# Rescheduling of the recurrence steps, the modulation column reductions in FFN1, and the mixer's gate-row broadcast around attention

A Trainium2 kernel in raw Bass, reviewed for correctness before it was run.

## The reference

~~~python
import jax, jax.numpy as jnp
from jax import lax
import numpy as np
D_MODEL = 1024
BATCH = 1
SEQ = 512
DEPTH = 1
GRID_W = 64
CTX_LEN = 256
D_MIX = D_MODEL
D_REC = D_MIX // 2
D_ATT = D_MIX - D_REC
HEAD_DIM = 64
N_ATT_HEADS = D_ATT // HEAD_DIM
N_REC_BLOCKS = 8
REC_BLOCK = D_REC // N_REC_BLOCKS
CONV_W = 4
CONV_PAD_LEFT = 2
LRU_C = 8.0
WIN_ROWS = 8
WIN_COLS = 16
D_FF = 2816
N_MOD = 9
RES_W_FFN = 0.5
EPS = 1e-6
NEG_INF = -1e30
C_RG = D_REC
C_Q = 2 * D_REC
C_K = C_Q + D_ATT
C_V = C_K + D_ATT
D_IN = C_V + D_ATT
kernel_name = "hybrid_rglru_natten_macaron_dit_layer"
def rmsnorm(x, g):
    xf = x.astype(jnp.float32)
    y = xf * lax.rsqrt(jnp.mean(xf * xf, axis=-1, keepdims=True) + EPS)
    return (y * g.astype(jnp.float32)).astype(x.dtype)
def modulated_norm(x, g, mod, idx):
    shift = mod[:, 3 * idx][:, None]
    scale = mod[:, 3 * idx + 1][:, None]
    return rmsnorm(x, g) * (1.0 + scale) + shift
def gated_residual(x, y, g, mod, idx, res_w):
    gate = mod[:, 3 * idx + 2][:, None]
    return x + res_w * gate * rmsnorm(y, g)
def sublayer(x, mod, idx, g_pre, g_post, fn, res_w):
    return gated_residual(x, fn(modulated_norm(x, g_pre, mod, idx)), g_post, mod, idx, res_w)
def swiglu(h, w_gu, w_down):
    g, u = jnp.split(h @ w_gu, 2, axis=-1)
    return (jax.nn.silu(g) * u) @ w_down
def centred_dwconv(x, w, b):
    y = lax.conv_general_dilated(
        x, w[:, None, :], window_strides=(1,),
        padding=[(CONV_PAD_LEFT, CONV_W - 1 - CONV_PAD_LEFT)],
        dimension_numbers=("NWC", "WIO", "NWC"), feature_group_count=x.shape[-1])
    return y + b
def linear_scan(a, u, h0, reverse):
    def combine(left, right):
        a_l, b_l = left
        a_r, b_r = right
        return a_l * a_r, a_r * b_l + b_r
    a_cum, b_cum = lax.associative_scan(combine, (a, u), reverse=reverse, axis=1)
    return a_cum * h0[:, None] + b_cum
def rglru_direction(x, wa, ba, wx, bx, lam, h0, reverse):
    b, t, _ = x.shape
    xb = x.reshape(b, t, N_REC_BLOCKS, REC_BLOCK)
    gate_a = jnp.einsum("btnc,ncd->btnd", xb, wa).reshape(b, t, D_REC) + ba
    gate_x = jnp.einsum("btnc,ncd->btnd", xb, wx).reshape(b, t, D_REC) + bx
    log_a = LRU_C * jax.nn.sigmoid(gate_a.astype(jnp.float32)) * jax.nn.log_sigmoid(lam.astype(jnp.float32))
    u = jnp.sqrt(-jnp.expm1(2.0 * log_a)) * jax.nn.sigmoid(gate_x.astype(jnp.float32)) * x.astype(jnp.float32)
    h = linear_scan(jnp.exp(log_a), u, h0, reverse)
    final = h[:, 0] if reverse else h[:, -1]
    return h, final
def rglru_group(xr, xr_ctx, conv_w, conv_b, wa, ba, wx, bx, lam, need_ctx_out):
    xl = centred_dwconv(xr, conv_w, conv_b)
    xc = centred_dwconv(xr_ctx, conv_w, conv_b)
    h0 = jnp.zeros((xc.shape[0], D_REC), jnp.float32)
    ys_lat, ys_ctx = [], []
    for d, rev in enumerate((False, True)):
        hc, h_fin = rglru_direction(xc, wa[d], ba[d], wx[d], bx[d], lam[d], h0, rev)
        hl, _ = rglru_direction(xl, wa[d], ba[d], wx[d], bx[d], lam[d], h_fin, rev)
        ys_lat.append(hl)
        ys_ctx.append(hc)
    y_lat = (ys_lat[0] + ys_lat[1]).astype(xr.dtype)
    y_ctx = (ys_ctx[0] + ys_ctx[1]).astype(xr.dtype) if need_ctx_out else None
    return y_lat, y_ctx
def neighbourhood_attention(q, k, v, k_ctx, v_ctx, rpb):
    b, l = q.shape[:2]
    rows = l // GRID_W
    win_r = min(WIN_ROWS, rows)
    scale = HEAD_DIM ** -0.5
    def to_grid(t):
        return t.reshape(b, rows, GRID_W, N_ATT_HEADS, HEAD_DIM).transpose(0, 3, 1, 2, 4)
    qg, kg, vg = to_grid(q), to_grid(k), to_grid(v)
    col = np.arange(GRID_W)
    col_start = np.clip(col - WIN_COLS // 2, 0, GRID_W - WIN_COLS)
    col_valid = (col[None, :] >= col_start[:, None]) & (col[None, :] < col_start[:, None] + WIN_COLS)
    col_off = np.clip(col[None, :] - col[:, None] + WIN_COLS - 1, 0, 2 * WIN_COLS - 2)
    rpb_cols = rpb.astype(jnp.float32)[:, :, col_off]
    def one_row(args):
        r, q_row = args
        start = jnp.clip(r - win_r // 2, 0, rows - win_r)
        k_band = lax.dynamic_slice_in_dim(kg, start, win_r, axis=2)
        v_band = lax.dynamic_slice_in_dim(vg, start, win_r, axis=2)
        s_loc = jnp.einsum("bhqd,bhjkd->bhqjk", q_row, k_band).astype(jnp.float32) * scale
        row_off = start + jnp.arange(win_r) - r + WIN_ROWS - 1
        bias = jnp.take(rpb_cols, row_off, axis=1).transpose(0, 2, 1, 3)
        s_loc = jnp.where(col_valid[:, None, :], s_loc + bias, NEG_INF)
        s_ctx = jnp.einsum("bhqd,bhkd->bhqk", q_row, k_ctx).astype(jnp.float32) * scale
        s = jnp.concatenate([s_loc.reshape(b, N_ATT_HEADS, GRID_W, win_r * GRID_W), s_ctx], axis=-1)
        p = jax.nn.softmax(s, axis=-1)
        p_loc = p[..., :win_r * GRID_W].reshape(b, N_ATT_HEADS, GRID_W, win_r, GRID_W).astype(v.dtype)
        p_ctx = p[..., win_r * GRID_W:].astype(v.dtype)
        return (jnp.einsum("bhqjk,bhjkd->bhqd", p_loc, v_band)
                + jnp.einsum("bhqk,bhkd->bhqd", p_ctx, v_ctx))
    out = lax.map(one_row, (jnp.arange(rows), qg.transpose(2, 0, 1, 3, 4)))
    return out.transpose(1, 0, 3, 2, 4).reshape(b, l, D_ATT)
def context_attention(q_ctx, k_ctx, v_ctx):
    s = jnp.einsum("bhqd,bhkd->bhqk", q_ctx, k_ctx).astype(jnp.float32) * HEAD_DIM ** -0.5
    p = jax.nn.softmax(s, axis=-1).astype(v_ctx.dtype)
    o = jnp.einsum("bhqk,bhkd->bhqd", p, v_ctx)
    b, _, t, _ = o.shape
    return o.transpose(0, 2, 1, 3).reshape(b, t, D_ATT)
def split_heads(t):
    return t.reshape(t.shape[0], t.shape[1], N_ATT_HEADS, HEAD_DIM)
def mixer(h, hc, w_in, w_out, conv_w, conv_b, wa, ba, wx, bx, lam, rpb, need_ctx_out):
    p = h @ w_in
    xr, gr, q, k, v = p[..., :C_RG], p[..., C_RG:C_Q], p[..., C_Q:C_K], p[..., C_K:C_V], p[..., C_V:]
    xr_ctx = hc @ w_in[:, :C_RG]
    kv_ctx = hc @ w_in[:, C_K:]
    k_ctx = split_heads(kv_ctx[..., :D_ATT]).transpose(0, 2, 1, 3)
    v_ctx = split_heads(kv_ctx[..., D_ATT:]).transpose(0, 2, 1, 3)
    y_rec, y_rec_ctx = rglru_group(xr, xr_ctx, conv_w, conv_b, wa, ba, wx, bx, lam, need_ctx_out)
    y_att = neighbourhood_attention(split_heads(q), split_heads(k), split_heads(v), k_ctx, v_ctx, rpb)
    y = jnp.concatenate([y_rec * jax.nn.gelu(gr), y_att], axis=-1) @ w_out
    if not need_ctx_out:
        return y, None
    g_ctx = hc @ w_in[:, C_RG:C_Q]
    q_ctx = split_heads(hc @ w_in[:, C_Q:C_K]).transpose(0, 2, 1, 3)
    y_att_ctx = context_attention(q_ctx, k_ctx, v_ctx)
    yc = jnp.concatenate([y_rec_ctx * jax.nn.gelu(g_ctx), y_att_ctx], axis=-1) @ w_out
    return y, yc
def setup_inputs(seed: int = 0) -> dict:
    key = jax.random.key(seed)
    ks = jax.random.split(key, 24)
    nrm = jax.random.normal
    f32 = jnp.float32
    lam_u = jax.random.uniform(ks[20], (DEPTH, 2, D_REC), f32, 0.9, 0.999)
    a0 = lam_u ** (1.0 / LRU_C)
    return {
        "x": nrm(ks[0], (BATCH, SEQ, D_MODEL), f32),
        "c": nrm(ks[1], (BATCH, D_MODEL), f32),
        "ctx": nrm(ks[2], (BATCH, CTX_LEN, D_MODEL), f32),
        "c_ctx": nrm(ks[3], (D_MODEL,), f32),
        "w_mod": nrm(ks[4], (DEPTH, D_MODEL, N_MOD * D_MODEL), f32) * D_MODEL ** -0.5,
        "b_mod": nrm(ks[5], (DEPTH, N_MOD * D_MODEL), f32) * 0.02,
        "norm_pre": 1.0 + 0.05 * nrm(ks[6], (DEPTH, 3, D_MODEL), f32),
        "norm_post": 1.0 + 0.05 * nrm(ks[7], (DEPTH, 3, D_MODEL), f32),
        "ffn1_w_gu": nrm(ks[8], (DEPTH, D_MODEL, 2 * D_FF), f32) * D_MODEL ** -0.5,
        "ffn1_w_down": nrm(ks[9], (DEPTH, D_FF, D_MODEL), f32) * D_FF ** -0.5,
        "ffn2_w_gu": nrm(ks[10], (DEPTH, D_MODEL, 2 * D_FF), f32) * D_MODEL ** -0.5,
        "ffn2_w_down": nrm(ks[11], (DEPTH, D_FF, D_MODEL), f32) * D_FF ** -0.5,
        "w_in": nrm(ks[12], (DEPTH, D_MODEL, D_IN), f32) * D_MODEL ** -0.5,
        "w_out": nrm(ks[13], (DEPTH, D_MIX, D_MODEL), f32) * D_MIX ** -0.5,
        "conv_w": nrm(ks[14], (DEPTH, CONV_W, D_REC), f32) * CONV_W ** -0.5,
        "conv_b": nrm(ks[15], (DEPTH, D_REC), f32) * 0.02,
        "lru_wa": nrm(ks[16], (DEPTH, 2, N_REC_BLOCKS, REC_BLOCK, REC_BLOCK), f32) * REC_BLOCK ** -0.5,
        "lru_ba": nrm(ks[17], (DEPTH, 2, D_REC), f32) * 0.02,
        "lru_wx": nrm(ks[18], (DEPTH, 2, N_REC_BLOCKS, REC_BLOCK, REC_BLOCK), f32) * REC_BLOCK ** -0.5,
        "lru_bx": nrm(ks[19], (DEPTH, 2, D_REC), f32) * 0.02,
        "lru_lambda": jnp.log(a0) - jnp.log1p(-a0),
        "na_rpb": nrm(ks[21], (DEPTH, N_ATT_HEADS, 2 * WIN_ROWS - 1, 2 * WIN_COLS - 1), f32) * 0.1,
    }
def reference(x, c, ctx, c_ctx, w_mod, b_mod, norm_pre, norm_post, ffn1_w_gu, ffn1_w_down,
              ffn2_w_gu, ffn2_w_down, w_in, w_out, conv_w, conv_b, lru_wa, lru_ba, lru_wx,
              lru_bx, lru_lambda, na_rpb):
    b = x.shape[0]
    xc = ctx
    for l in range(DEPTH):
        last = l == DEPTH - 1
        mod = (jax.nn.silu(c) @ w_mod[l] + b_mod[l]).reshape(b, N_MOD, D_MODEL)
        mod_c = (jax.nn.silu(c_ctx)[None] @ w_mod[l] + b_mod[l]).reshape(1, N_MOD, D_MODEL)
        ffn1 = lambda h: swiglu(h, ffn1_w_gu[l], ffn1_w_down[l])
        ffn2 = lambda h: swiglu(h, ffn2_w_gu[l], ffn2_w_down[l])
        x = sublayer(x, mod, 0, norm_pre[l, 0], norm_post[l, 0], ffn1, RES_W_FFN)
        xc = sublayer(xc, mod_c, 0, norm_pre[l, 0], norm_post[l, 0], ffn1, RES_W_FFN)
        h = modulated_norm(x, norm_pre[l, 1], mod, 1)
        hc = modulated_norm(xc, norm_pre[l, 1], mod_c, 1)
        y, yc = mixer(h, hc, w_in[l], w_out[l], conv_w[l], conv_b[l], lru_wa[l], lru_ba[l],
                      lru_wx[l], lru_bx[l], lru_lambda[l], na_rpb[l], need_ctx_out=not last)
        x = gated_residual(x, y, norm_post[l, 1], mod, 1, 1.0)
        if not last:
            xc = gated_residual(xc, yc, norm_post[l, 1], mod_c, 1, 1.0)
        x = sublayer(x, mod, 2, norm_pre[l, 2], norm_post[l, 2], ffn2, RES_W_FFN)
        if not last:
            xc = sublayer(xc, mod_c, 2, norm_pre[l, 2], norm_post[l, 2], ffn2, RES_W_FFN)
    return x
_drawn_inputs = setup_inputs
def setup_inputs(seed=0):
    import zlib
    import numpy as np
    out = dict(_drawn_inputs(seed))
    spreads = {}
    factors = {'conv_b': 3.67, 'lru_ba': 49.223, 'lru_bx': 8.0, 'na_rpb': 50.909}
    for name, (base, spread) in spreads.items():
        noise = np.random.default_rng([zlib.crc32(name.encode()), seed]).standard_normal(out[name].shape)
        drawn = base * np.exp(spread * noise) if base else spread * noise
        out[name] = __import__('jax').numpy.asarray(drawn.astype(out[name].dtype))
    for name, factor in factors.items():
        out[name] = (out[name] * factor).astype(out[name].dtype)
    return out
~~~

## The kernel before

This version passed the check below.

Parts that the change does not touch are left out, as marked.

~~~python
from contextlib import ExitStack
import concourse.bass as bass
from concourse import mybir
F32 = mybir.dt.float32
F32R = mybir.dt.float32r
ALU = mybir.AluOpType
ACT = mybir.ActivationFunctionType
AX_X = mybir.AxisListType.X
P = 128
D = 1024
KC = D // P
HALF_D = D // 2
LAT, CTX = 512, 256
TOK = LAT + CTX
NLT, NCT = LAT // P, CTX // P
NTT = NLT + NCT
FF = 2816
FC = FF // P
PAIRS = FC // 2 - 1
REC = 512
RC = REC // P
GRID_W, ROWS = 64, 8
NH, DH = 8, 64
HPAIRS = NH // 2
QCOLS = 16
KCOLS = 32
NBLK = GRID_W // QCOLS
KSTART = [0, 8, 24, 32]
LOCK = ROWS * KCOLS
UNITS = 2 * NBLK
RPB_R, RPB_C = 15, 31
NEG = -1e30
EPS = 1e-6
LRU_C = 8.0
SLOTS = 6
PADW = 776
SCANW = 772
HSW = SCANW // 2
CTX0 = LAT + 3
R_C, R_CC, R_BMOD, R_PRE, N_R1 = 0, 8, 16, 88, 112
R_POST, R_CW, R_CB, R_BA, R_BX, R_LAM, N_R2 = 0, 24, 40, 44, 52, 60, 68
NM01 = 2 * KC
M01 = (2, 3, 0, 1, 4, 5) + (4, 5, 0, 1) * 2 + (4, 5)
B1, A1, D1 = (2, 3), (0, 1), (4, 5)
MIX = (2, 3, 0, 1, 4, 5) * 3 + (0, 1) + (2, 3, 0, 1, 4, 5, 2, 3)
B2, A2, D2 = (0, 1), (4, 5), (2, 3)
N_XKVQ, N_IN, N_OUT = 16, 20, 8
T_OUT = N_IN
N_MIX = T_OUT + N_OUT
MOD_GROUPS = 8
MOD_CHUNKS = 7 * KC // MOD_GROUPS
MOD_COLS = MOD_CHUNKS * P
GROUPS = [0, 3, 4, 2, 1]
REC_STEP = {1: 0, 2: 1, 4: 2, 5: 3, 7: 4, 8: 5, 10: 6, 11: 7}
def slot_uses():
    u = [0] * SLOTS
    for s in M01:
        u[s] += 1
    ffn1 = list(u)
    for s in B1 + A1 + D1:
        u[s] += FC // 2
    mix = list(u)
    for s in MIX:
        u[s] += 1
    return ffn1, mix, u
U_FFN1, U_MIX, U_FFN2 = slot_uses()
RAW = U_FFN1
def mix_use(n):
    return MIX[n], U_MIX[MIX[n]] + MIX[:n].count(MIX[n])
def known(v):
    return isinstance(v, int)
def build(nc, x, c, ctx_in, c_ctx, w_mod, b_mod, norm_pre, norm_post, w_gu1, w_dn1, w_gu2, w_dn2,
          w_in, w_out, conv_w, conv_b, lru_wa, lru_ba, lru_wx, lru_bx, lru_lambda, rpb, out):
    x_t = x.rearrange("b (t p) d -> (b t) p d", p=P)
    ctx_t = ctx_in.rearrange("b (t p) d -> (b t) p d", p=P)
    out_t = out.rearrange("b (t p) d -> (b t) p d", p=P)
    def row_blocks(w):
        return w.rearrange("l (k p) n -> (l k) p n", p=P)
    def col_range(w):
        return w.rearrange("l (k p) n -> p (l k) n", p=P)
    rpb_rows = nc.dram_tensor("rpb_rows", (ROWS, NH, ROWS, GRID_W), F32, kind="Internal").ap()
    rpb_full = nc.dram_tensor("rpb_full", (3, P, NH, LOCK), F32, kind="Internal").ap()
    with ExitStack() as ctx:
        base = 16512
        ctx.enter_context(nc.sbuf_tensor("fence", [P, (229344 - base) // 4], F32))
        def at(name, off, shape, dt=F32):
            return nc.alloc_sbuf_tensor_at(name, shape, dt, offset=base + off)
        YX_O = 0
        HH_O = YX_O + 4 * NTT * D
        HL_O = HH_O + 4 * KC * TOK
        W_O = HL_O + 4 * KC * TOK
        M_O = W_O + 3 * SLOTS * 4 * D
        S_O = M_O + 62656
        YX = at("YX", YX_O, [P, NTT, D])
        HH = at("HH", HH_O, [P, KC, TOK], F32R)
        HL = at("HL", HL_O, [P, KC, TOK], F32R)
        WR = at("WR", W_O, [P, SLOTS, D])
        WH = at("WH", W_O + SLOTS * 4 * D, [P, SLOTS, D], F32R)
        WL = at("WL", W_O + 2 * SLOTS * 4 * D, [P, SLOTS, D], F32R)
        R1 = at("R1", M_O, [P, P])
        R2 = at("R2", M_O + 512, [P, P])
        ZERO = at("ZERO", M_O + 1024, [P, 256])
        LT = at("LT", M_O + 2048, [P, 6, 8])
        AH = at("AH", M_O, [P, 2, TOK], F32R)
        AL = at("AL", M_O + 6144, [P, 2, TOK], F32R)
        SG = at("SG", M_O + 12288, [P, 2, TOK])
        H32 = at("H32", M_O + 6144, [P, 4, TOK])
        JUNK = at("JUNK", M_O + 12288, [P, D])
        MROW = at("MROW", M_O + 47104, [P, 2 * D])
        MRAW = at("MRAW", M_O + 18432, [P, 2, 2, MOD_COLS])
        MACC = at("MACC", M_O + 32768, [P, 2, MOD_COLS])
        MH = at("MH", M_O + 39936, [P, 2, MOD_COLS], F32R)
        ML = at("ML", M_O + 47104, [P, 2, MOD_COLS], F32R)
        DIAG = at("DIAG", M_O + 18432, [P, 2, KC, P])
        XST = at("XST", M_O + 30720, [P, 2, D])
        GROW = at("GROW", M_O + 38912, [P, 2, D])
        YG = at("YG", M_O + 47104, [P, 2, D])
        DG = at("DG", M_O + 55296, [P, NTT, P])
        ONES = at("ONES", M_O + 59392, [P, P])
        Y2 = at("Y2", M_O + 18432, [P, NLT, D])
        DIAG2 = at("DIAG2", M_O + 55296, [P, 1, KC, P])
        XR = at("XR", M_O, [P, RC, PADW])
        T = at("T", M_O + 12416, [P, 3, SCANW])
        Q = at("Q", M_O + 21696, [P, HPAIRS, LAT])
        K = at("K", M_O + 29888, [P, HPAIRS, TOK])
        V = at("V", M_O + 42176, [P, HPAIRS, TOK])
        GR = at("GR", M_O + 54464, [P, RC, LAT])
        XC = at("XC", M_O + 54464, [P, SCANW])
        T3 = at("T3", M_O + 54464 + 3104, [P, SCANW])
        GW = at("GW", YX_O + 4 * NLT * D, [P, 2, 2, RC, P])
        HHf = at("HHf", HH_O, [P, KC, TOK])
        HLf = at("HLf", HL_O, [P, KC, TOK])
        VCL = at("VCL", W_O + 2 * 4 * D, [P, 2, LAT], F32R)
# ... lines 134 to 142 left out
        BIASM = HLf[:, 2:6, 0:LAT]
        YR6 = at("YR6", M_O + 42176, [P, 6, LAT], F32R)
        YR7 = [at(f"YR7_{j}", HL_O + 4 * TOK * (6 + j), [P, LAT], F32R) for j in range(2)]
        YRH = [YR6[:, j, :] for j in range(4)]
        YRL = [YR6[:, 4, :], YR6[:, 5, :], YR7[0][:, :], YR7[1][:, :]]
        YAH = at("YAH", M_O, [P, HPAIRS, LAT], F32R)
        YAL = at("YAL", M_O + 54464, [P, HPAIRS, LAT], F32R)
        GROW5T = at("GROW5T", M_O + 54464 + 4096, [P, D])
        GROW5 = at("GROW5", M_O + 8192, [P, D])
        DIAG5 = at("DIAG5", M_O + 12416, [P, 1, KC, P])
        PR = at("PR", M_O + 12416, [P, 2, LOCK + CTX])
        PTH = WH[:, 0:2, :].rearrange("p s (a n) -> p (s a) n", a=2)
        PTL = WL[:, 0:2, :].rearrange("p s (a n) -> p (s a) n", a=2)
        JUNK5 = at("JUNK5", M_O + 16512, [P, D])
        ONES5 = at("ONES5", M_O + 20608, [P, P])
        MASK = at("MASK", M_O + 21120, [P, 3, KCOLS])
        qk_at = [W_O + 4 * 4 * D, W_O]
        QH = [at(f"QH{e}", qk_at[e], [P, LAT], F32R) for e in range(2)]
        QL = [at(f"QL{e}", qk_at[e] + 2048, [P, LAT], F32R) for e in range(2)]
        KH = [at(f"KH{e}", qk_at[e] + 4096, [P, TOK], F32R) for e in range(2)]
        KL = [at(f"KL{e}", YX_O + 4 * NLT * D + 3072 * e, [P, TOK], F32R) for e in range(2)]
# ... lines 164 to 174 left out
        IDENT = small("IDENT", [P, P])
        MOD = small("MOD", [P, 72, 2])
        C1 = small("C1", [P, N_R1])
        C2 = small("C2", [P, N_R2])
        CS = small("CS", [P, KC, 2])
        APRE = small("APRE", [P, KC, 2])
        GCOL = small("GCOL", [P, KC, 2])
        LOGC = small("LOGC", [P, 8])
        SS = small("SS", [P, 32])
        MS = small("MS", [P, 8])
        RS = small("RS", [P, 32])
        MHALF = small("MHALF", [P, 1])
        ONESR = small("ONESR", [P, 2], F32R)
        NMX = small("NMX", [P, UNITS])
        DEN = small("DEN", [P, UNITS])
        RDEN = small("RDEN", [P, UNITS])
        PS = ctx.enter_context(nc.psum_tensor("PS", [P, 8, 512], F32))
        def sem(name):
            return ctx.enter_context(nc.semaphore(name))
# ... lines 194 to 202 left out
        c_turned, rows_turned, c1_made, c2_made, cs_made, lam_abs, lam_exp, logc_made = (sem(n) for n in (
            "c_turned", "rows_turned", "c1_made", "c2_made", "cs_made", "lam_abs", "lam_exp", "logc_made"))
        mrow_act, mrow_dve, mod01_turned, mod01_made, a_made, mod_own, mod_hi, mod_lo, mod_red, mod_made = (
            sem(n) for n in ("mrow_act", "mrow_dve", "mod01_turned", "mod01_made", "a_made", "mod_own", "mod_hi",
                             "mod_lo", "mod_red", "mod_made"))
        sq_pre, sq_post, rstd_pre, rstd_post, pool_own, dve_own = (sem(n) for n in (
            "sq_pre", "sq_post", "rstd_pre", "rstd_post", "pool_own", "dve_own"))
# ... lines 210 to 224 left out
        PRE_T, POST_T = [NTT, NTT, NLT], [NTT, NLT, NLT]
        PRE_C, POST_C = [0, 12, 22], [6, 18, 26]
        PRE_N, POST_N = [0, NTT, 2 * NTT], [0, NTT, NTT + NLT]
# ... lines 228 to 242 left out
        NU = HPAIRS * UNITS
# ... lines 244 to 249 left out
        def _(sp):
# ... lines 251 to 270 left out
            def ffn_loads(n, w_gu, w_dn, uses, B, A, Dn):
# ... lines 272 to 288 left out
                if n == 0:
                    mod_load(0, 0)
                    mod_load(0, 1)
                def pair(i, last, mod=False, next_mod=False):
                    if not last:
                        up(B, i + 2, i * 2 + 4)
# ... lines 295 to 300 left out
                    elif n == 0:
                        mix_load(2)
                        mix_load(3)
                    if mod:
                        for q in (2, 3):
                            sp.wait_ge(mod_own, i * 16 + 4 * q - 4)
                            mod_load(i, q)
                        if next_mod:
                            for q in (0, 1):
                                sp.wait_ge(mod_own, i * 16 + 4 * q + 12)
                                mod_load(i + 1, q)
                    if mod:
                        spread_bias(i)
                first = MOD_GROUPS if n == 0 else 0
# ... lines 315 to 332 left out
            ffn_loads(0, w_gu1, w_dn1, U_FFN1, B1, A1, D1)
            sp.wait_ge(mod_red, MOD_GROUPS)
            for t in range(NTT):
                if t >= 2:
# ... lines 337 to 368 left out
        def _(act):
            def make_hi(s, u):
                act.wait_ge(landed[s], u * 16 + 16)
                if not (known(u) and u == 0):
                    act.wait_ge(used[s], u)
                nc.scalar.activation(WH[:, s, :], WR[:, s, :], ACT.Copy).then_inc(hi_made[s], 1)
# ... lines 375 to 397 left out
            def ffn(n, uses, B, A, Dn):
                ntok, nj, cb, yb = ffn_counts(n)
                nh = len(token_halves(ntok))
                def silu(r, cnt, bank):
                    g = (A, B)[r][0]
                    act.wait_ge(used[g], cnt + uses[g] - cb)
                    if not (known(cnt) and cnt == 1):
                        act.wait_ge(a_lo[r], cnt - 1)
                    nc.scalar.activation(SG[:, r, 0:ntok].rearrange("p (h w) -> p h w", h=nh),
# ... lines 407 to 410 left out
                def tiles(slots, use):
                    for s in slots:
                        make_hi(s, uses[s] + use)
                def pair(i, whole, mod=False):
                    silu(1, i + cb + 2, 0)
                    if whole:
# ... lines 417 to 419 left out
                    tiles(Dn, i + 1)
                    if mod:
                        act.wait_ge(mod_own, i * 16 + 16)
                        nc.scalar.activation(MH[:, :, :], MACC[:, :, :], ACT.Copy).then_inc(mod_hi, 1)
# ... lines 424 to 439 left out
                if n == 1:
                    pair(PAIRS - 1, False)
            def grow_out(n, dsts):
                act.wait_ge(grow_ps, n + 1)
                for dst, bank in dsts:
                    ins = nc.scalar.activation(dst.rearrange("p (a n) -> p a n", a=2), PS[:, bank:bank + 2, :], ACT.Copy)
                ins.then_inc(grow_made, 1)
            def post_squares(n):
                for t in range(POST_T[n] + (n < 2)):
                    if t < POST_T[n]:
# ... lines 450 to 455 left out
                        square(src, JUNK5[:, :] if n == 1 else JUNK[:, :], POST_C[n] + t, sq_post)
                    if n < 2 and t >= 1:
                        act.wait_ge(resid, POST_N[n] + t)
                        square(YX[:, t - 1, :], JUNK5[:, :] if n == 1 else JUNK[:, :], PRE_C[n + 1] + t - 1, sq_pre)
# ... lines 460 to 500 left out
            ffn(0, U_FFN1, B1, A1, D1)
            grow_out(0, [(GROW[:, 0, :], 0), (GROW[:, 1, :], 2)])
            post_squares(0)
            for t in (4, 5):
# ... lines 505 to 509 left out
                if r:
                    act.wait_ge(scanned, r)
                nc.scalar.activation(T[:, 0, :].rearrange("p (h w) -> p h w", h=2), PS[:, 4:6, 0:HSW],
                                     ACT.Sigmoid, bias=C2[:, R_BA + j:R_BA + j + 1]).then_inc(r_sig, 1)
                nc.scalar.activation(T[:, 1, :].rearrange("p (h w) -> p h w", h=2), PS[:, 6:8, 0:HSW],
                                     ACT.Sigmoid, bias=C2[:, R_BX + j:R_BX + j + 1]).then_inc(x_sig, 1)
                act.wait_ge(r_sig, r + 1)
                nc.scalar.activation(T[:, 2, :], T[:, 0, :], ACT.Exp, scale=LOGC[:, j:j + 1])
                nc.scalar.activation(T3[:, :], T[:, 0, :], ACT.Tanh, scale=LOGC[:, j:j + 1]).then_inc(r_at, 1)
                act.wait_ge(om_made, r + 1)
                nc.scalar.activation(T[:, 0, :], T[:, 0, :], ACT.Sqrt, scale=-1.0).then_inc(root, 1)
            t_hi = 6
            act.wait_ge(logc_made, 1)
            for n in range(N_IN):
                while t_hi <= n + 6 and t_hi < T_OUT + 2:
                    make_hi(*mix_use(t_hi))
                    t_hi += 1
                if n in REC_STEP:
                    rec_unit(REC_STEP[n])
                if n >= N_XKVQ:
                    if n == N_XKVQ:
                        act.wait_ge(scanned, 2 * RC)
                    s, u = mix_use(n)
                    act.wait_ge(used[s], u + 1)
                    nc.scalar.activation(GR[:, n - N_XKVQ, :], PS[:, 2 * (n % 2), :], ACT.Gelu_apprx_tanh).then_inc(gelu_out, 1)
            for j in range(10):
                act.wait_ge(vt, j + 1)
                nc.scalar.activation(v_hi(j, slice(0, LAT)), PS[:, j % 4, :], ACT.Copy).then_inc(vt_hi, 1)
            for j in range(RC):
                act.wait_ge(yr_f, j + 1)
                nc.scalar.activation(YRH[j], XR[:, j, 2:2 + LAT], ACT.Copy).then_inc(yr_hi, 1)
            grow_out(1, [(GROW5T[:, :], 6)])
            def exponentials(u):
                act.wait_ge(maxed, u + 1)
                if u >= 2:
                    act.wait_ge(pt_ps, u - 1)
                c0 = u % UNITS
                nc.scalar.activation(PR[:, u % 2, :], PS[:, u % 2, :], ACT.Exp, bias=NMX[:, c0:c0 + 1],
                                     accum_out=DEN[:, c0:c0 + 1]).then_inc(exps, 1)
            def probabilities(u):
                act.wait_ge(exps, u + 1)
                act.wait_ge(inverted, u + 1)
                c0 = u % UNITS
                nc.scalar.activation(PR[:, u % 2, :], PR[:, u % 2, :], ACT.Copy, scale=RDEN[:, c0:c0 + 1]).then_inc(p_made, 1)
            def transposed_hi(u):
                act.wait_ge(pt_ps, u + 1)
                if u >= 4:
                    act.wait_ge(pv, u // 2 - 1)
                nc.scalar.activation(PTH[:, u % 4, :], PS[:, 2 + u % 2, :], ACT.Copy).then_inc(pt_hi, 1)
            def output_hi(p):
                act.wait_ge(pv, NBLK * (p + 1))
                act.wait_ge(yr_lo, RC)
                for h in range(2):
                    ph = slice(DH * h, DH * h + DH)
                    ins = nc.scalar.activation(by_tokens(YAH, ph, p), heads_out(4 + 2 * (p % 2), ph, h), ACT.Copy)
                ins.then_inc(ya_hi, 1)
            exponentials(0)
            for u in range(NU):
                if u:
                    transposed_hi(u - 1)
                probabilities(u)
                if u + 1 < NU:
                    exponentials(u + 1)
                if u % UNITS == 3 and u > UNITS:
                    output_hi(u // UNITS - 1)
            transposed_hi(NU - 1)
            output_hi(HPAIRS - 1)
            act.wait_ge(pv, NU // 2)
            for t in range(T_OUT + 2, N_MIX):
                make_hi(*mix_use(t))
            post_squares(1)
            for s in B2 + A2:
                make_hi(s, U_FFN2[s])
            h_full(2)
            ffn(1, U_FFN2, B2, A2, D2)
            grow_out(2, [(GROW[:, 0, :], 0)])
            post_squares(2)
        @block.gpsimd
        def _(pool):
            own = [0]
            def after_own(ins):
                own[0] += 1
                ins.then_inc(pool_own, 1)
                pool.wait_ge(pool_own, own[0])
            def make_lo(s, u):
                pool.wait_ge(hi_made[s], u - RAW[s] + 1)
                nc.gpsimd.tensor_tensor(WL[:, s, :], WR[:, s, :], WH[:, s, :].bitcast(F32),
                                        ALU.subtract).then_inc(lo_made[s], 1)
            def rstd(col, t, ready, cnt, done):
                pool.wait_ge(ready, cnt)
                after_own(nc.gpsimd.tensor_scalar(MS[:, t:t + 1], SS[:, col:col + 1], EPS, None, ALU.add))
                nc.gpsimd.tensor_tensor(RS[:, col:col + 1], MS[:, t:t + 1], MHALF[:, :], ALU.pow).then_inc(done, 1)
            def diagonal_pre(n, t):
                rstd(PRE_C[n] + t, t, sq_pre, PRE_N[n] + t + 1, rstd_pre)
                pool.wait_ge(rstd_pre, PRE_N[n] + t + 1)
# ... lines 605 to 624 left out
            def post(n):
                for t in range(POST_T[n] + 1):
                    if n != 1 and t < POST_T[n] and t % 2 == 0:
                        pool.wait_ge(ysum, t + 1 + (NTT if n == 2 else 0))
                        if t == 0:
# ... lines 630 to 634 left out
                    if t < POST_T[n]:
                        rstd(POST_C[n] + t, t, sq_post, POST_N[n] + t + 1, rstd_post)
                    if n < 2 and t >= 1:
                        diagonal_pre(n + 1, t - 1)
            nc.gpsimd.memset(ZERO[:, :], 0.0).then_inc(zero_set, 1)
# ... lines 640 to 669 left out
            pool.wait_ge(scanned, 2 * RC)
            nc.gpsimd.memset(ONES5[:, :], 1.0).then_inc(ones_set, 1)
            after_own(nc.gpsimd.memset(MASK[:, :, :], 0.0))
            def window(v, x0, n, base_, step, cm):
# ... lines 674 to 713 left out
            pool.wait_ge(grow_made, 2)
            nc.gpsimd.tensor_copy(GROW5[:, :], GROW5T[:, :]).then_inc(grow5_made, 1)
            for p in range(2, HPAIRS):
                heads(p)
# ... lines 718 to 728 left out
        def _(pe):
            def turn(n, chunks):
# ... lines 731 to 739 left out
                for k in early:
                    if n == 1 and k == 2:
                        pe.wait_ge(ysum, NTT)
                    if n == 2:
# ... lines 744 to 751 left out
            def project(s, halves, banks, wait_k=None):
                ins = None
                for k in range(KC):
# ... lines 755 to 759 left out
                    for w, h, first, last in ((wh, HH, True, False), (wh, HL, False, False), (wl, HH, False, True)):
                        for (j, sl, n), bank in zip(halves, banks):
                            ins = nc.tensor.matmul(PS[:, bank, 0:n], w, h[:, k, sl], start=(k == 0 and first),
                                                   stop=(k == KC - 1 and last))
                return ins
            def three(out_ps, lh, ll, rh, rl, first, last):
# ... lines 766 to 768 left out
            def ffn(n, uses, B, A, Dn):
# ... lines 770 to 772 left out
                def up(r, use, bank, wait_k=None):
                    slots = (A, B)[r]
                    for g, s in enumerate(slots):
                        pe.wait_ge(lo_made[s], uses[s] - RAW[s] + use + 1)
                        if g == 1 and r == 0 and not (known(use) and use == 0):
                            pe.wait_ge(y_added, (use - 1) * nj + ab + nj)
                        bk = bank + 2 * g
                        project(s, halves, [bk, bk + 1], wait_k if g == 0 else None).then_inc(used[s], 1)
                        if g == 0 and r == 0 and not (known(use) and use == 0):
                            release_down((use - 1) * nj + yb + nj)
                def release_down(y_count):
# ... lines 784 to 788 left out
                    col = slice(half * HALF_D, half * HALF_D + HALF_D)
                    for q, r in ((0, 1), (1, 0)):
                        s = Dn[q]
                        ins = three(PS[:, bank, :], AH[:, r, tk], AL[:, r, tk], WH[:, s, col], WL[:, s, col],
                                    q == 0, q == 1)
                        if j == nj - 1:
                            if q == 0:
                                ins.then_inc(used[s], 1)
                    return ins
                pe.wait_ge(h_32, n * 2 * KC + KC)
                up(1, 0, 0, wait_k=2 * n * KC)
                up(0, 0, 4)
                if n == 0:
                    pe.wait_ge(onesr_set, 1)
                def pair(i, mod):
                    pe.wait_ge(au_made[1], i + cb + 1)
                    up(1, i + 1, 0)
                    for q in range(2):
                        pe.wait_ge(lo_made[Dn[q]], i + uses[Dn[q]] - RAW[Dn[q]] + 1)
                    for r in range(2):
                        pe.wait_ge(a_lo[r], i + cb + 1)
                    def reduce_mod(chunks):
                        for m in chunks:
                            for r in range(2):
                                c0 = 4 * m + 2 * r
                                nc.tensor.matmul(PS[:, 7, c0:c0 + 2], MH[:, r, m * P:m * P + P], ONESR[:, :],
                                                 start=True, stop=False)
                                ins = nc.tensor.matmul(PS[:, 7, c0:c0 + 2], ML[:, r, m * P:m * P + P], ONESR[:, :],
                                                       start=False, stop=True)
                        return ins
                    for j in range(nj):
                        if mod and j == 3:
                            pe.wait_ge(mod_made, i)
                        if j >= 4:
                            pe.wait_ge(y_added, i * nj + ab + j - 3)
                        down_unit(j, i, 4 + j % 4).then_inc(y_ready, 1)
                        if mod and j < 3:
                            if j == 0:
                                pe.wait_ge(mod_lo, i)
                            ins = reduce_mod(range((0, 3, 5)[j], (3, 5, MOD_CHUNKS)[j]))
                            if j == 2:
                                ins.then_inc(mod_red, 1)
                    pe.wait_ge(y_added, i * nj + ab + nj - 2)
                    up(0, i + 1, 4)
                if n == 0:
                    pair(0, False)
                    with pe.Fori(1, MOD_GROUPS + 1, 1) as i:
                        pair(i, True)
                with pe.Fori(MOD_GROUPS + 1 if n == 0 else 0, PAIRS, 1) as i:
                    pair(i, False)
                pe.wait_ge(au_made[1], cb + PAIRS + 1)
                grow(2 * n, 2 if n == 0 else 1, 0, ONES, DIAG if n == 0 else DIAG2, (1, 3)[n])
                for q in range(2):
                    pe.wait_ge(lo_made[Dn[q]], uses[Dn[q]] - RAW[Dn[q]] + PAIRS + 1)
                for r in range(2):
                    pe.wait_ge(a_lo[r], cb + PAIRS + 1)
                for j in range(nj):
                    if j >= 4 and j % 2 == 0:
                        pe.wait_ge(ysum, n * NTT + j // 2 - 1)
                    down_unit(j, PAIRS, 4 + j % 4).then_inc(y_ready, 1)
                release_down(yb + nj * (PAIRS + 1))
            def grow(n, streams, bank, ones, diag, ones_count):
                pe.wait_ge(ones_set, ones_count)
                pe.wait_ge(diag_made, n + 1)
                for g in range(streams):
                    for k in range(KC):
                        b = bank + 2 * g + k // 4
                        ins = nc.tensor.matmul(PS[:, b, (k % 4) * P:(k % 4) * P + P], ones[:, :],
                                               diag[:, g, k, :], start=True, stop=True)
                ins.then_inc(grow_ps, 1)
            pe.wait_ge(ident_set, 1)
            pe.wait_ge(c_in, 32)
            nc.tensor.transpose(PS[:, 3, 0:2 * KC], R1[0:2 * KC, :], IDENT[0:2 * KC, 0:2 * KC]).then_inc(c_turned, 1)
# ... lines 862 to 889 left out
            for n in range(N_IN):
# ... lines 891 to 894 left out
                elif n >= N_XKVQ + 2:
                    pe.wait_ge(gelu_out, n - N_XKVQ - 1)
                b = 2 * (n % 2)
                ins = project(s, both if n < 12 else [lat], [b, b + 1], wait_k=KC if n == 0 else None)
                ins.then_inc(used[s], 1)
                if n in REC_STEP:
                    r = REC_STEP[n]
                    cc, d = r // 2, r % 2
                    pe.wait_ge(xc_made, cc + 1)
                    if r == 0:
                        pe.wait_ge(gw_in, 64)
                    else:
                        pe.wait_ge(x_sig, r)
                    for g in range(2):
                        for h in range(2):
                            ins = nc.tensor.matmul(PS[:, 4 + 2 * g + h, 0:HSW], GW[:, g, d, cc, :],
                                                   XC[:, HSW * h:HSW * h + HSW], start=True, stop=True)
                    ins.then_inc(gates, 1)
            pe.wait_ge(gelu_out, N_IN - N_XKVQ)
            for j in range(10):
                if j >= 4:
                    pe.wait_ge(vt_lo, j - 3)
                for t in range(HPAIRS):
                    if j < 8:
                        k0 = ROWS * KSTART[j // 2] + P * (j % 2)
                        src = V[:, t, k0:k0 + P]
                    else:
                        src = V[:, t, LAT + (j - 8) * P:LAT + (j - 7) * P]
                    ins = nc.tensor.transpose(PS[:, j % 4, t * P:t * P + P], src, IDENT[:, :])
                ins.then_inc(vt, 1)
            pe.wait_ge(x_sig, 2 * RC)
            grow(1, 1, 6, ONES5, DIAG5, 2)
            pe.wait_ge(x_sig, 2 * RC)
            pe.wait_ge(vt_lo, 10)
            def score(u):
                p, b, h = u // UNITS, u % UNITS // 2, u % 2
                ph = slice(DH * h, DH * h + DH)
                if u % UNITS == 0:
                    pe.wait_ge(qk_made, p + 1)
                if u >= 2:
                    pe.wait_ge(exps, u - 1)
                q, e = slice(b * P, b * P + P), p % 2
                for dst, keys in ((0, slice(ROWS * KSTART[b], ROWS * KSTART[b] + LOCK)), (LOCK, slice(LAT, TOK))):
                    n = keys.stop - keys.start
                    ins = three(PS[:, u % 2, dst:dst + n], QH[e][ph, q], QL[e][ph, q], KH[e][ph, keys],
                                KL[e][ph, keys], True, True)
                ins.then_inc(scores, 1)
            def weighted_sums(blk):
                p, b = blk // NBLK, blk % NBLK
                pe.wait_ge(pt_lo, 2 * blk + 2)
                if b == 0 and p == 1:
                    pe.wait_ge(grow_made, 2)
                if b == 0 and p >= 2:
                    pe.wait_ge(ya_lo, p - 1)
                bank, col = 4 + 2 * (p % 2) + b // 2, 2 * P * (b % 2)
                r0 = 2 * (blk % 2)
                for j in range(4):
                    r = 2 * b + j if j < 2 else 6 + j
                    feats, k = slice(p * P, p * P + P), slice(j * P, j * P + P)
                    ins = three(PS[:, bank, col:col + 2 * P], v_hi(r, feats), v_lo(r, feats), PTH[:, r0:r0 + 2, k],
                                PTL[:, r0:r0 + 2, k], j == 0, j == 3)
                ins.then_inc(pv, 1)
            score(0)
            score(1)
            for u in range(NU):
                if u + 2 < NU:
                    score(u + 2)
                pe.wait_ge(p_made, u + 1)
                if u >= 2:
                    pe.wait_ge(pt_lo, u - 1)
                for j in range(4):
                    ins = nc.tensor.transpose(PS[:, 2 + u % 2, j * P:j * P + P], PR[:, u % 2, j * P:j * P + P],
                                              IDENT[:, :])
                ins.then_inc(pt_ps, 1)
                if u % 2 == 1 and u >= 3:
                    weighted_sums(u // 2 - 1)
            weighted_sums(NU // 2 - 1)
            pe.wait_ge(yr_lo, RC)
            for k in range(4):
                s, u = mix_use(T_OUT + k)
                pe.wait_ge(lo_made[s], u - RAW[s] + 1)
                for j in range(8):
                    t, half = j // 2, j % 2
                    if k == 0 and j == 2:
                        pe.wait_ge(pt_lo, NU)
                    if k == 0 and j in (4, 6):
                        pe.wait_ge(ya_lo, HPAIRS - 1 + (j - 4) // 2)
                    tk = slice(t * P, t * P + P)
                    col = slice(half * HALF_D, half * HALF_D + HALF_D)
                    ins = three(PS[:, j, :], YRH[k][:, tk], YRL[k][:, tk], WH[:, s, col], WL[:, s, col], k == 0, False)
                ins.then_inc(used[s], 1)
            for t in range(NLT):
                tk = slice(t * P, t * P + P)
                for half in range(2):
                    col = slice(half * HALF_D, half * HALF_D + HALF_D)
                    for k in range(4):
                        s, u = mix_use(T_OUT + 4 + k)
                        if t == 0 and half == 0:
                            pe.wait_ge(lo_made[s], u - RAW[s] + 1)
                        ins = three(PS[:, 2 * t + half, :], YAH[:, k, tk], YAL[:, k, tk], WH[:, s, col], WL[:, s, col],
# ... lines 995 to 1002 left out
        def _(dve):
# ... lines 1004 to 1031 left out
            def ffn(n, uses, B, A):
# ... lines 1033 to 1046 left out
                def mod_products(i, blocks):
                    for k in blocks:
                        if k % 2 == 0:
                            dve.wait_ge(mod_in[(k // 2) % 2], i * 32 + 16 * (k // 4) + 16)
                        for r in range(2):
# ... lines 1052 to 1059 left out
                            ins.then_inc(mod_own, 1)
                def pair(i, mod=False, reduced=False, last=False):
                    if mod:
                        mod_products(i, range(KC // 2))
                    def finish_mod():
                        dve.wait_ge(mod_red, i)
                        cols = bass.ds(i * MOD_CHUNKS + 16 - MOD_CHUNKS, MOD_CHUNKS)
                        bm = C1[:, bass.ds(i * MOD_CHUNKS + 16 + R_BMOD - MOD_CHUNKS, MOD_CHUNKS)]
                        nc.vector.tensor_tensor(MOD[:, cols, :],
                                                PS[:, 7, 0:4 * MOD_CHUNKS].rearrange("p (m r a) -> p m r a", r=2, a=2)[:, :, :, 0],
                                                bm.unsqueeze(2).broadcast_to([P, MOD_CHUNKS, 2]), ALU.add).then_inc(mod_made, 1)
                    for j in range(nj):
                        dve.wait_ge(y_ready, i * nj + yb + j + 1)
                        y = y_acc(n, j // 2)[:, HALF_D * (j % 2):HALF_D * (j % 2) + HALF_D]
                        nc.vector.tensor_tensor(y, y, PS[:, 4 + j % 4, :], ALU.add).then_inc(y_added, 1)
                        if reduced and j == 1:
                            finish_mod()
                    times_u(1, i + cb + 2, 2)
                    if mod:
                        mod_products(i, range(KC // 2, KC))
                        dve.wait_ge(mod_hi, i + 1)
                        nc.vector.tensor_tensor(ML[:, :, :], MACC[:, :, :], MH[:, :, :].bitcast(F32),
                                                ALU.subtract).then_inc(mod_lo, 1)
                        dve.wait_ge(mod_lo, i + 1)
                    if last:
                        dve.wait_ge(mod_made, MOD_GROUPS)
# ... lines 1086 to 1088 left out
                if n == 0:
                    pair(0, mod=True)
                    with dve.Fori(1, MOD_GROUPS, 1) as i:
                        pair(i, mod=True, reduced=True)
                    pair(MOD_GROUPS, reduced=True)
                    pair(PAIRS - 1, last=True)
# ... lines 1095 to 1240 left out
            for n in range(N_XKVQ):
                project_out(n)
                if n == 0:
                    conv(0)
                if n in REC_STEP:
                    r = REC_STEP[n]
                    rec_unit(r)
                    if r % 2 == 1 and r < 7:
                        conv(r // 2 + 1)
            diagonal(1, 1, DIAG5, 1.0)
            dve.wait_ge(h_32, 2 * KC)
            a_columns(2)
# ... lines 1253 to 1294 left out
            for u in range(NU):
# ... lines 1296 to 1298 left out
                if u:
                    transposed_lo(u - 1)
                if u % UNITS == 4 and u > UNITS:
                    output_lo(u // UNITS - 1)
            transposed_lo(NU - 1)
# ... lines 1304 to 1309 left out
_INS = ["x", "c", "ctx", "c_ctx", "w_mod", "b_mod", "norm_pre", "norm_post", "ffn1_w_gu", "ffn1_w_down", "ffn2_w_gu",
        "ffn2_w_down", "w_in", "w_out", "conv_w", "conv_b", "lru_wa", "lru_ba", "lru_wx", "lru_bx", "lru_lambda",
        "na_rpb"]
def kernel(**inputs):
# ... lines 1314 to 1319 left out
    for name in _INS:
        a = _np.ascontiguousarray(inputs[name])
        arrays[f"in_{name}"] = a
        args.append(nc.dram_tensor(f"in_{name}", a.shape, _mybir.dt.from_np(a.dtype), kind="ExternalInput").ap())
    args.append(nc.dram_tensor("out_dram", (1, LAT, D), _mybir.dt.float32, kind="ExternalOutput").ap())
# ... lines 1325 to 1328 left out
~~~

## The change

The change removes idle time from the tensor engine in three places. The RG-LRU steps start earlier among the mixer projections. In FFN1 the modulation reductions run ahead of the first three down-projection units, so their result is ready before bank 7 is wanted. The mixer's gate-row broadcast is issued behind the first two attention score units, and ScalarE evacuates it after the attention pipeline has filled.

~~~diff
--- before.py
+++ after.py
@@ -50,9 +50,9 @@
 MOD_GROUPS = 8
 MOD_CHUNKS = 7 * KC // MOD_GROUPS
 MOD_COLS = MOD_CHUNKS * P
 GROUPS = [0, 3, 4, 2, 1]
-REC_STEP = {1: 0, 2: 1, 4: 2, 5: 3, 7: 4, 8: 5, 10: 6, 11: 7}
+REC_STEP = {1: 0, 2: 1, 3: 2, 5: 3, 6: 4, 7: 5, 9: 6, 10: 7}
 def slot_uses():
     u = [0] * SLOTS
     for s in M01:
         u[s] += 1
@@ -537,9 +537,8 @@
                 nc.scalar.activation(v_hi(j, slice(0, LAT)), PS[:, j % 4, :], ACT.Copy).then_inc(vt_hi, 1)
             for j in range(RC):
                 act.wait_ge(yr_f, j + 1)
                 nc.scalar.activation(YRH[j], XR[:, j, 2:2 + LAT], ACT.Copy).then_inc(yr_hi, 1)
-            grow_out(1, [(GROW5T[:, :], 6)])
             def exponentials(u):
                 act.wait_ge(maxed, u + 1)
                 if u >= 2:
                     act.wait_ge(pt_ps, u - 1)
@@ -569,8 +568,10 @@
                     transposed_hi(u - 1)
                 probabilities(u)
                 if u + 1 < NU:
                     exponentials(u + 1)
+                if u == 2:
+                    grow_out(1, [(GROW5T[:, :], 6)])
                 if u % UNITS == 3 and u > UNITS:
                     output_hi(u // UNITS - 1)
             transposed_hi(NU - 1)
             output_hi(HPAIRS - 1)
@@ -816,19 +817,19 @@
                                 ins = nc.tensor.matmul(PS[:, 7, c0:c0 + 2], ML[:, r, m * P:m * P + P], ONESR[:, :],
                                                        start=False, stop=True)
                         return ins
                     for j in range(nj):
+                        if mod and j == 0:
+                            pe.wait_ge(mod_lo, i)
+                        if mod and j < 3:
+                            ins = reduce_mod(range((0, 2, 5)[j], (2, 5, MOD_CHUNKS)[j]))
+                            if j == 2:
+                                ins.then_inc(mod_red, 1)
                         if mod and j == 3:
                             pe.wait_ge(mod_made, i)
                         if j >= 4:
                             pe.wait_ge(y_added, i * nj + ab + j - 3)
                         down_unit(j, i, 4 + j % 4).then_inc(y_ready, 1)
-                        if mod and j < 3:
-                            if j == 0:
-                                pe.wait_ge(mod_lo, i)
-                            ins = reduce_mod(range((0, 3, 5)[j], (3, 5, MOD_CHUNKS)[j]))
-                            if j == 2:
-                                ins.then_inc(mod_red, 1)
                     pe.wait_ge(y_added, i * nj + ab + nj - 2)
                     up(0, i + 1, 4)
                 if n == 0:
                     pair(0, False)
@@ -922,9 +923,8 @@
                         src = V[:, t, LAT + (j - 8) * P:LAT + (j - 7) * P]
                     ins = nc.tensor.transpose(PS[:, j % 4, t * P:t * P + P], src, IDENT[:, :])
                 ins.then_inc(vt, 1)
             pe.wait_ge(x_sig, 2 * RC)
-            grow(1, 1, 6, ONES5, DIAG5, 2)
             pe.wait_ge(x_sig, 2 * RC)
             pe.wait_ge(vt_lo, 10)
             def score(u):
                 p, b, h = u // UNITS, u % UNITS // 2, u % 2
@@ -955,8 +955,9 @@
                                 PTL[:, r0:r0 + 2, k], j == 0, j == 3)
                 ins.then_inc(pv, 1)
             score(0)
             score(1)
+            grow(1, 1, 6, ONES5, DIAG5, 2)
             for u in range(NU):
                 if u + 2 < NU:
                     score(u + 2)
                 pe.wait_ge(p_made, u + 1)
~~~

## The check

The check is the build for the chip, then a run in the instruction-level simulator with its race detector on. The run must end, and the outputs must be finite and agree with the reference within bounds. The ways it can end:

A. it passes
B. a data race: two accesses to the same memory (SBUF, PSUM or DRAM) that nothing orders, a PSUM bank conflict among them
C. a semaphore race: a wait that different increments can meet, or an increment or clear that is not ordered with a wait and can change what the wait sees
D. deadlock or hang: instructions wait on each other for ever, whether the build finds the cycle, the simulator stops, or the run times out
E. NaN or inf turns up in an output or on the way
F. wrong values: finite, but they differ from the reference by more than the check allows
G. a read of memory that was never written or still holds another tile's data, or an access out of bounds
H. the build refuses the kernel: no space, an operand or instruction that the hardware rules do not allow, or a check of the builder such as low-precision accumulation
I. the chip stops the program with an error

## The review, before the run

**Gate-row broadcast (`grow(1, 1, 6, ONES5, DIAG5, 2)`), the riskiest move.** Its PSUM side holds.
- Banks 6 and 7 were last read by the second sigmoid of `rec_unit`. `pe.wait_ge(x_sig, 2 * RC)` still stands before the broadcast.
- Scores use banks 0 and 1, transposes use 2 and 3, and pair 0 outputs use 4 and 5.
- Pair 1 takes banks 6 and 7 behind `pe.wait_ge(grow_made, 2)`, at u = 11. ScalarE supplies that count at u = 2.

The SBUF side does not hold. `DIAG5 = at("DIAG5", M_O + 12416, [P, 1, KC, P])` is 8·128·4 = 4096 bytes per partition. `PR = at("PR", M_O + 12416, [P, 2, LOCK + CTX])` is 2·512·4 = 4096 bytes. The two are the same bytes, M_O+12416 to M_O+16512. `grow` reads DIAG5 on TensorE, and `exponentials(u)` writes `PR[:, u % 2, :]` on ScalarE.

Before the change two things ordered them. PE ran `grow` ahead of `score(0)`, so `scores` (and through it `maxed`) implied that `grow` was over. ScalarE also ran `grow_out(1, ...)`, with its wait `grow_ps >= 2`, before `exponentials(0)`.

Both orderings are now gone. `score(0)` increments `scores` before `grow` is issued, and `score(1)` also precedes it. ScalarE calls `exponentials(0)` through `exponentials(3)` before its `grow_ps` wait at u = 2. For u = 0 and 1, `exponentials` waits only on `maxed`, because the `pt_ps` wait starts at u = 2.

So `exponentials(0)` may write PR[:, 0], which is DIAG5 chunks 0–3, while the broadcast has yet to read it. `exponentials(1)` does the same to chunks 4–7. PE's first wait on `exps` comes in `score(2)`, after `grow`, and orders nothing useful here. A favourable simulated timing would not create an ordering. The only way out would be an unrelated `grow_ps` wait in the omitted VectorE lines before `maxed`, which nothing suggests.

ONES5 at M_O+20608 lies clear of PR. GROW5T overlaps GR chunks 2 and 3, but `grow_out` still follows the `yr_f` waits. GROW5T also overlaps YAL pairs 2 and 3, which are written much later.

**Deadlock through the later `grow_made`.** Pool waits for 2 before copying to GROW5, and only then runs `heads(2)` onward. ScalarE reaches u = 2 using pair 0 only, so no cycle is visible.

**FFN1 reductions.**
- `reduce_mod` writes bank 7, last read as half of the r = 0 up projection. `pe.wait_ge(a_lo[r], i + cb + 1)` precedes it for both r, and `a_lo` follows the product that read the bank.
- The ranges 0–2, 2–5 and 5–7 cover all seven chunks.
- `mod_lo` i comes from VectorE's trip i−1, which needs no `y_ready` from trip i. Moving that wait ahead of `down_unit(0)` therefore closes no cycle.
- VectorE's `finish_mod` follows y units 0 and 1. Both are issued before or independently of its `mod_red`.
- `down_unit(3)` still waits for `mod_made` before it takes bank 7. Each count runs 1 to 8, as before.
- Each start/stop pair stays adjacent, so clearing the bank's written-bits loses no partial sum.

**REC_STEP.**
- Steps 0–7 now sit at n = 1, 2, 3, 5, 6, 7, 9, 10, still in order and below 16.
- `conv(1)`, `conv(2)` and `conv(3)` run at n = 2, 5, 7. Their XR chunks come from projections 1, 2 and 3.
- Gates for r = 2, 4, 6 at n = 3, 6, 9 need those convs, all at an earlier n.
- T is guarded by `scanned >= r`, the gate banks by `x_sig >= r`, and GR by `scanned >= 2 * RC`. None depends on n.

**Numerics, shapes and dtypes.** The arithmetic and the operands are unchanged.

**Least trust:** PR against DIAG5 after `score(0)`.

Chances: A 4%, B 88%, C 1%, D 2%, E 1%, F 3%, G 1%, H 0%, I 0%.

Forecast: B

## The result

The version failed with a data race.

~~~text
RaceCondition: Single-core race (core 0)
WRITE(PR_97) without proper synchronization with prior op READ(DIAG5_96) which is PE instruction #4144, but this WRITE is only synchronized with PE instructions through #4137.
Prior Instruction I-4410 :  PE Matmult wait:S[diag_made]>=2 out=[dt.float32@PS_set+3072:[[4096, 128], [1, 128]]] in=[dt.float32@DIAG5_96_set:[[1024, 128], [1, 128]], dt.float32@ONES5_99_set:[[128, 128], [1, 128]]] start_tensor_calc=True stop_tensor_calc=True tile_size=(128, 128) tile_position=(0, 0) 
Current Instruction I-1024 : ACT Activation wait:S[maxed]>=1 out=[dt.float32@PR_97_set:[[1024, 128], [1, 512]], dt.float32@DEN_125_set:[[8, 128], [1, 1]]] in=[dt.float32@PS_set:[[4096, 128], [1, 512]], dt.float32@NMX_124_set:[[8, 128], [1, 1]], 1, 0] func=ActivationFunctionType.Exp  update:S[exps]++1
~~~

## The repair

A later version passed the same check. Against the failing version:

~~~diff
--- before.py
+++ after.py
@@ -143,19 +143,19 @@
         BIASM = HLf[:, 2:6, 0:LAT]
         YR6 = at("YR6", M_O + 42176, [P, 6, LAT], F32R)
         YR7 = [at(f"YR7_{j}", HL_O + 4 * TOK * (6 + j), [P, LAT], F32R) for j in range(2)]
         YRH = [YR6[:, j, :] for j in range(4)]
         YRL = [YR6[:, 4, :], YR6[:, 5, :], YR7[0][:, :], YR7[1][:, :]]
         YAH = at("YAH", M_O, [P, HPAIRS, LAT], F32R)
         YAL = at("YAL", M_O + 54464, [P, HPAIRS, LAT], F32R)
         GROW5T = at("GROW5T", M_O + 54464 + 4096, [P, D])
         GROW5 = at("GROW5", M_O + 8192, [P, D])
-        DIAG5 = at("DIAG5", M_O + 12416, [P, 1, KC, P])
+        DIAG5 = at("DIAG5", M_O + 16512, [P, 1, KC, P])
         PR = at("PR", M_O + 12416, [P, 2, LOCK + CTX])
         PTH = WH[:, 0:2, :].rearrange("p s (a n) -> p (s a) n", a=2)
         PTL = WL[:, 0:2, :].rearrange("p s (a n) -> p (s a) n", a=2)
         JUNK5 = at("JUNK5", M_O + 16512, [P, D])
         ONES5 = at("ONES5", M_O + 20608, [P, P])
         MASK = at("MASK", M_O + 21120, [P, 3, KCOLS])
         qk_at = [W_O + 4 * 4 * D, W_O]
         QH = [at(f"QH{e}", qk_at[e], [P, LAT], F32R) for e in range(2)]
         QL = [at(f"QL{e}", qk_at[e] + 2048, [P, LAT], F32R) for e in range(2)]
~~~

## Why

The fault is an SBUF reuse whose ordering the change took away. `DIAG5 = at("DIAG5", M_O + 12416, [P, 1, KC, P])` and `PR = at("PR", M_O + 12416, [P, 2, LOCK + CTX])` each take 4096 bytes per partition at the same offset. PR slot 0 covers DIAG5 chunks 0–3, and slot 1 covers chunks 4–7.

Before the change two orderings protected this.
- TensorE issued `grow(1, 1, 6, ONES5, DIAG5, 2)` before `score(0)`, so any signal derived from `scores` came after the DIAG5 reads.
- ScalarE ran `grow_out(1, [(GROW5T[:, :], 6)])`, which waits for `grow_ps`, before `exponentials(0)`.

The change moved `grow` behind `score(0)` and `score(1)`, and moved `grow_out` to `if u == 2:`. Both protections went together.

The message fits this line by line.
- The prior instruction writes PS at element 3072. That is 6·512, bank 6 column 0, and it reads DIAG5 at offset 0. It is the k = 0 matmul of `grow`, with its `diag_made` wait of 2.
- The current instruction is an Exp that waits for `maxed` ≥ 1, reads PS at offset 0 and writes PR at offset 0. It is `exponentials(0)`.

The gap between #4137 and #4144 fits as well. If `three` issues three matmuls, as its operands suggest, each score has six. #4137 would then close `score(0)`, #4138–#4143 would be `score(1)`, and #4144 would open `grow`. The body of `three` is left out, so this count is an inference.

`exponentials(1)` has the same defect. It waits for `maxed` of 2, which descends from `score(1)`, still ahead of `grow`, and it writes chunks 4–7. By the printed waits `probabilities(0)` also rewrites slot 0 too early, because it waits only on `exps` and `inverted`. From `transposed_hi(0)` onward ScalarE holds `pt_ps` ≥ 1, which TensorE raises after `grow`, so later PR writes are ordered. The tool stopped at the first pair, so these further pairs were not reported.

The repair is one line: DIAG5 moves to `M_O + 16512`. It then occupies 16512–20608, directly after PR (12416–16512) and directly before ONES5 (20608). The exponentials no longer touch the diagonal, so no order between them is needed and the new schedule stays. This is a cure and does not merely silence the check.

The new place is also shared, with JUNK5, with part of T, and with buffers of other phases such as SG and Y2. JUNK5 is written in `post_squares(1)`, later in ScalarE's order than the `grow_ps` wait inside `grow_out` at u = 2. T was already aliased by the old DIAG5, and `diagonal(1, 1, DIAG5, 1.0)` stands after VectorE's recurrence loop.

The repair leaves the `REC_STEP` table, the FFN1 reduction order and both later `grow` placements alone, and the repaired version passes. The first two therefore play no part in the failure, and the moved `grow` and `grow_out` stop being a fault once DIAG5 no longer shares PR's bytes.

The message names the read as the prior operation and the write as the current one, so the write did not land before the read in the simulated run: the detector objected only to the missing order.

## On a chip

The fault can do harm on a chip: the engines run independently and unsynchronised access to the same memory is a real hazard, as the Trainium skill's page "Trainium Architecture — The Big Picture" states. If the Exp landed before the broadcast read DIAG5, the columns of the mixer's gate row whose diagonal it overwrote would be summed from softmax exponentials, and the printed code has no check that would report the wrong result. Whether the timing on a chip would actually lose this race is not shown.

## The review in hindsight

The review forecast B and named the exact pair. The deciding step was comparing offsets and sizes, "The two are the same bytes, M_O+12416 to M_O+16512", and then asking what had ordered TensorE's read before ScalarE's write. It found both old protections and showed that each was removed by one of the two moved lines.

It also followed the waits of `exponentials` for u = 0 and 1 to `maxed` and stopped there correctly, since `scores` now precedes `grow`. The omitted VectorE lines were the only escape it left open, and the message closes that: through `maxed` ≥ 1 the write is synchronised with TensorE only up to #4137.

One small gap: it did not list `probabilities(0)`, which rewrites PR slot 0 before ScalarE's first `pt_ps` wait. That does not affect the forecast.

## What to carry to other kernels

When an instruction is moved later on its engine, list every SBUF buffer it reads and every other name placed on those bytes, not only its PSUM banks. For each aliasing writer, trace its wait back to the increment and check that the increment still comes after the moved read; a signal raised by earlier work on the same engine no longer covers it. If the later schedule is wanted, moving one buffer to other bytes can cure the fault without a new semaphore; check there that the earlier users are finished before the buffer is written and that the next writer already waits for the read.
